# A change to a kernel

A Trainium2 kernel in raw Bass. Each change is traced through the code before it is run; then its result is given, and at the end why.

## The inputs

From the reference program:

~~~python
D_MODEL = 1024
BATCH = 1
SEQ = 128
DEPTH = 1
DEC_BATCH = 1
DEC_SEQ = 512
PAST_LEN = 128
GRID_W = 64
N_HEADS = 8
KV_HEADS = 2
HEAD_DIM = 128
Q_GROUP = N_HEADS // KV_HEADS
ATTN_WIDTH = N_HEADS * HEAD_DIM
KV_WIDTH = KV_HEADS * HEAD_DIM
WINDOW = 128
BLOCK = 128
ROPE_BASE = 10000.0
ROPE_AXIS_FREQS = HEAD_DIM // 4
LRU_WIDTH = 1024
LRU_BLOCKS = 8
LRU_BLOCK_W = LRU_WIDTH // LRU_BLOCKS
LRU_C = 8.0
CONV_W = 4
CONV_PAD_LEFT = 2
PEER_HEADS = 8
N_KEYS = 128
N_EXPERTS = N_KEYS * N_KEYS
PK_DIM = 256
PK_HALF = PK_DIM // 2
PEER_TOPK = 16
PEER_CHUNK = 128
NORM_EPS = 1e-6
NEG_INF = -1e30
IN_COLS = ATTN_WIDTH + 2 * KV_WIDTH + 2 * LRU_WIDTH + 2 * D_MODEL
IN_SPLITS = (ATTN_WIDTH,
             ATTN_WIDTH + KV_WIDTH,
             ATTN_WIDTH + 2 * KV_WIDTH,
             ATTN_WIDTH + 2 * KV_WIDTH + LRU_WIDTH,
             ATTN_WIDTH + 2 * KV_WIDTH + 2 * LRU_WIDTH,
             ATTN_WIDTH + 2 * KV_WIDTH + 2 * LRU_WIDTH + D_MODEL)
~~~

The reference program's inputs, by name, type and shape:

~~~text
x_prompt: float32 [1, 128, 1024]
x_sample: float32 [1, 512, 1024]
c: float32 [1, 1024]
cache_k: float32 [1, 1, 128, 2, 128]
cache_v: float32 [1, 1, 128, 2, 128]
state_h_fwd: float32 [1, 1, 1024]
state_h_bwd: float32 [1, 1, 1024]
c_ctx: float32 [1024]
norm_attn_g: float32 [1, 1024]
norm_ffn_g: float32 [1, 1024]
final_g: float32 [1024]
w_ada: float32 [1, 1024, 6144]
b_ada: float32 [1, 6144]
w_in: float32 [1, 1024, 5632]
attn_sink: float32 [1, 8]
conv_w: float32 [1, 4, 1024]
conv_b: float32 [1, 1024]
lru_w_a: float32 [1, 2, 8, 128, 128]
lru_b_a: float32 [1, 2, 1024]
lru_w_i: float32 [1, 2, 8, 128, 128]
lru_b_i: float32 [1, 2, 1024]
lru_lambda: float32 [1, 2, 1024]
w_attn_o: float32 [1, 1024, 1024]
w_rnn_o: float32 [1, 1024, 1024]
w_out: float32 [1, 1024, 1024]
peer_w_q: float32 [1, 1024, 2048]
peer_keys: float32 [1, 8, 2, 128, 128]
peer_u: float32 [1, 16384, 1024]
peer_v: float32 [1, 16384, 1024]
~~~

## The kernel

This version passes the check below. Parts that the changes do not touch are left out, as marked.

~~~python
from contextlib import ExitStack
import concourse.bass as bass
from concourse import mybir
ALU = mybir.AluOpType
ACT = mybir.ActivationFunctionType
AX_X = mybir.AxisListType.X
F32 = mybir.dt.float32
U32 = mybir.dt.uint32
P = 128
GELU_C = 0.044715
GELU_S = 0.7978845608028654
NEG_BIG = -3.0e38
class Chain:
# ... lines 14 to 19 left out
    def wait(self, n=None):
        self.eng.wait_ge(self.sem, self.n if n is None else n)
# ... lines 22 to 24 left out
def hybrid_step(nc, ins, outs, ada_scratch):
    y_prompt, y_sample, new_k, new_v, new_hf, new_hb = outs
    D = ins["w_in"].shape[1]
    KD = D // P
    HD = ins["cache_k"].shape[-1]
    NKV = ins["cache_k"].shape[-2]
    NH = ins["attn_sink"].shape[-1]
    G = NH // NKV
    KVW = NKV * HD
    LB = ins["lru_w_a"].shape[2]
    HP = ins["peer_keys"].shape[1] * 2
    PH = HP // 2
    NKEY = ins["peer_keys"].shape[3]
    TOPK = 16
    SLOTS = PH * TOPK
    EPS = 1e-6
    SCALE = float(HD) ** -0.5
    TC = 256
# ... lines 43 to 48 left out
    TOK = [ins["x_prompt"].shape[1], ins["x_sample"].shape[1]]
    NT = [n // P for n in TOK]
    CH0 = [0, NT[0]]
    NCH = sum(NT)
    PHASES = (0, 1)
    CTX = TOK[1]
    bank, use, order = {}, {}, []
    bank_uses = [0] * 8
    def unit(key, b):
        bank[key] = b
        bank_uses[b] += 1
        use[key] = bank_uses[b]
        order.append(key)
# ... lines 62 to 72 left out
    assert len(ada_lru) == LB
    for i, n in enumerate(ada_first):
        unit(("ada", n), i % 4)
    unit(("mod",), 4)
    def norm1_units(ph):
        for t in range(NT[ph]):
            for i in range(2):
                unit((ph, "xt", t, i), 2 * (t % 2) + i)
    for ph in PHASES:
        if ph == 0:
            norm1_units(0)
        def gates(j):
            for g in range(4):
                unit((ph, "gate", j, g), 4 + g)
        def output_units(a, o):
            for m in range(KD):
                unit((ph, o, m), 4 + m % 4)
                if m + AHEAD < KD:
                    unit((ph, a, m + AHEAD), m % AHEAD)
        for j in range(LB):
            unit((ph, "xr", j), 2 * (j % 2))
# ... lines 94 to 100 stand in the diff
                gates(j - 1)
# ... lines 102 to 107 stand in the diff
            unit((ph, "kt"), 1)
        for h in range(NH):
            unit((ph, "q", h), 4 + h % G)
        qs = quads(ph)
        for h in range(G):
            unit((ph, "s", qs[0], h), h)
        for i, q in enumerate(qs):
            if i + 1 < len(qs):
                for h in range(G):
                    unit((ph, "s", qs[i + 1], h), h)
            unit((ph, "o", q), 6)
            if i == len(qs) - 1:
                unit((ph, "ga", 0), 0)
            for h in range(G):
                unit((ph, "pt", q, h), 4 + h % 2)
            if i:
                unit((ph, "ot", qs[i - 1]), 7)
        unit((ph, "ga", 1), 1)
        unit((ph, "ot", qs[-1]), 7)
        for m in range(2, AHEAD):
            unit((ph, "ga", m), m)
# ... lines 129 to 137 left out
        h2_units(NT[ph] - 1)
        if ph == 0:
            norm1_units(1)
        ada_after = {3 * i + 3: n for i, n in enumerate(ada_topk)}
        for hp in range(HP):
            unit((ph, "pq", hp), 4 + hp % 2)
            if hp:
                unit((ph, "sc", hp - 1), (hp - 1) % 2)
                if ph == 0 and hp in ada_after:
                    unit(("ada", ada_after[hp]), 2)
        unit((ph, "sc", HP - 1), (HP - 1) % 2)
        if ph == 0:
            unit(("state",), 7)
    WR = 4
    tiles, last_unit = [], {}
    def tile(key, unit_key):
        tiles.append(key)
        last_unit[key] = unit_key
    tile(("keys",), ("keys", HP // 4 - 1))
    for n in ada_first:
        tile(("ada", n), ("ada", n))
    for ph in PHASES:
# ... lines 160 to 165 stand in the diff
                    tile((ph, a, m + AHEAD), (ph, a, m + AHEAD + 1))
        for j in range(0, LB, 2):
            tile((ph, "xr", j), (ph, "xr", j + 1))
            tile((ph, "xg", j), (ph, "xg", j + 1))
            if ph == 0:
                for n in ada_lru[j:j + 2]:
# ... lines 172 to 178 stand in the diff
            tile((ph, "v"), (ph, "kv"))
        for h in range(0, NH, 2):
            tile((ph, "q", h), (ph, "q", h + 1))
        output_tiles("ga", "ao")
        for n in range(D // TC):
            tile((ph, "out", n), (ph, "mix", n, NT[ph] - 1))
        for i in range(0, HP, 2):
            tile((ph, "pq", i), (ph, "pq", i + 1))
# ... lines 187 to 194 stand in the diff
        if key[0] == "ada":
            w, c = ins["w_ada"][0], key[1] * TC
        else:
            ph, what, i = (*key, 0)[:3]
            w_in = ins["w_in"][0]
            w, c = {
                "xr": (w_in, C_XR + i * P), "xg": (w_in, C_XG + i * P),
                "gr": (w_in, C_GR + i * P), "ga": (w_in, C_GA + i * P),
                "k": (w_in, C_K), "v": (w_in, C_V), "q": (w_in, C_Q + i * P),
                "ro": (ins["w_rnn_o"][0], i * P), "ao": (ins["w_attn_o"][0], i * P),
                "out": (ins["w_out"][0], i * TC), "pq": (ins["peer_w_q"][0], i * P),
            }[what]
        return w.rearrange("(k p) n -> p k n", p=P)[:, :, c:c + TC]
    RING = 18
    C1 = CH0[1]
    steps = [[("u", C1)]] + [[("u", c + 1), ("v", c)] for c in range(C1, NCH - 1)] + [[("v", NCH - 1)]]
    DIAGS = 4
    SOFT_LAG = 22
    FRONT_V = SLOTS // 2
    PIECES = PH + 4
    EARLY_SLOTS, EARLY = 6, 36
    EARLY_ROWS = 2
    late_v = SLOTS - FRONT_V
    first_turns = [("u", C1, k) for k in range(EARLY)]
    for i in range(SLOTS - EARLY):
        first_turns.append(("u", C1, EARLY + i))
        n0, n1 = (j * late_v // (SLOTS - EARLY) for j in (i, i + 1))
        first_turns += [("v", 0, FRONT_V + k) for k in range(n0, n1)]
    step_turns = [first_turns] + [[(*step[n % len(step)], n // len(step)) for n in range(len(step) * SLOTS)]
                                  for step in steps[1:]]
    turns = [turn for part in step_turns for turn in part]
    diffs_at, begin = {}, 0
    for step, part in zip(steps, step_turns):
        done = EARLY_ROWS * (2 * PH - 2) if begin == 0 else 0
        if step[0][0] == "u" and step[0][1] + 1 < NCH:
            diffs_at[step[0][1] + 1] = begin + done + (len(part) - done) * PH // PIECES
        begin += len(part)
    u_end = {c: n for n, (table, c, k) in enumerate(turns) if table == "u" and k == SLOTS - 1}
    PIECES = PH + 4
    EARLY_SLOTS, EARLY = 6, 36
    EARLY_ROWS = 2
    late_v = SLOTS - FRONT_V
    first_turns = [("u", C1, k) for k in range(EARLY)]
    for i in range(SLOTS - EARLY):
        first_turns.append(("u", C1, EARLY + i))
        n0, n1 = (j * late_v // (SLOTS - EARLY) for j in (i, i + 1))
        first_turns += [("v", 0, FRONT_V + k) for k in range(n0, n1)]
    step_turns = [first_turns] + [[(*step[n % len(step)], n // len(step)) for n in range(len(step) * SLOTS)]
                                  for step in steps[1:]]
    turns = [turn for part in step_turns for turn in part]
    diffs_at, begin = {}, 0
    for step, part in zip(steps, step_turns):
        done = EARLY_ROWS * (2 * PH - 2) if begin == 0 else 0
        if step[0][0] == "u" and step[0][1] + 1 < NCH:
            diffs_at[step[0][1] + 1] = begin + done + (len(part) - done) * PH // PIECES
        begin += len(part)
    u_end = {c: n for n, (table, c, k) in enumerate(turns) if table == "u" and k == SLOTS - 1}
    taken = {"vector": 0, "tensor": 0}
    by, count_after = [], []
    for table, c, k in turns:
        by.append("tensor" if table == "v" and (c < NCH - 1 or k % 2 == 0) else "vector")
        taken[by[-1]] += 1
        count_after.append(taken[by[-1]])
    slot_of = [n % EARLY_SLOTS for n in range(EARLY)]
    slot_of += [(EARLY_SLOTS + n) % RING for n in range(len(turns) - EARLY)]
    held_before, fills, landings = [], [0] * RING, []
    holder = [None] * RING
    for n, r in enumerate(slot_of):
        held_before.append(holder[r])
        holder[r] = n
        fills[r] += 1
        landings.append(16 * fills[r])
# ... lines 267 to 273 stand in the diff
            return ctx.enter_context(nc.sbuf_tensor(name, shape, dt))
        def sem(name):
            return ctx.enter_context(nc.semaphore(name))
        N1 = TOK[1]
        TILE = KD * TC
        big = sb("big", [P, WR * TILE + 2 * KD * N1])
        w_tile = [big[:, s * TILE:(s + 1) * TILE].rearrange("p (k n) -> p k n", k=KD) for s in range(WR)]
        keys_tile = big[:, slot[("keys",)] * TILE:(slot[("keys",)] + 1) * TILE].rearrange("p (i d) -> p i d", i=HP)
        o_h = WR * TILE
        hT = big[:, o_h:o_h + KD * N1].rearrange("p (k n) -> p k n", k=KD)
        featT = big[:, o_h + KD * N1:o_h + 2 * KD * N1].rearrange("p (k n) -> p k n", k=KD)
        mix_region = sb("mix_region", [P, KD * N1])
        mixT = mix_region[:, :].rearrange("p (k n) -> p k n", k=KD)
        lru_w = mix_region[:, :].rearrange("p (w n e) -> p w n e", w=4, n=LB)
        top_v = mix_region[:, 0:4 * HP * TOPK].rearrange("p (t h k) -> p t h k", t=4, h=HP)
        top_i = mix_region[:, 4 * HP * TOPK:8 * HP * TOPK].bitcast(U32).rearrange("p (t h k) -> p t h k", t=4, h=HP)
        acc = [mix_region[:, (2 + i) * D:(3 + i) * D] for i in range(2)]
        assert 8 * HP * TOPK <= 2 * D
# ... lines 292 to 320 left out
        v_sb = attn[:, at_v:at_cos].rearrange("p (t n) -> p t n", n=KVW)
# ... lines 322 to 331 left out
        gf_row = sb("gf_row", [P, 2, D])
        final_row = sb("final_row", [P, D])
# ... lines 334 to 336 left out
        sp = sb("sp", [P, 8, 2 * LB])
        half_b = sb("half_b", [P, 4 * LB])
        nq = NKV * (NT[0] + NT[1])
        q_max, q_neg, q_dif, q_sum, q_es, q_tot, q_inv = (
            sb(n, [P, nq, G]) for n in ("q_max", "q_neg", "q_dif", "q_sum", "q_es", "q_tot", "q_inv"))
        nrm = sb("nrm", [P, 3 * NCH, 8])
        state = sb("state", [P, 2 * LB])
        state_out = sb("state_out", [2 * LB, P])
        eidx = sb("eidx", [P, NCH, SLOTS], U32)
        gw = sb("gw", [P, NCH, SLOTS])
        iota16 = sb("iota16", [P, TOPK])
        best = sb("best", [P, 3, SLOTS])
        pos = sb("pos", [P, 3, SLOTS], U32)
        sel = sb("sel", [P, 4, SLOTS])
        it_f = sb("it_f", [P, HP, TOPK])
        sred = sb("sred", [P, 2, PH])
        dots = sb("dots", [P, SLOTS])
# ... lines 354 to 359 stand in the diff
        ring += [big[:, i * D:(i + 1) * D] for i in range(WR * TILE // D)]
        ring += [big[:, o_h + KD * N1 + i * D:o_h + KD * N1 + (i + 1) * D] for i in range(KD * N1 // D)]
        assert len(ring) == RING
        late2 = mix_region[:, 2 * D:4 * D].rearrange("p (h n) -> p h n", h=HP)
        late34 = big[:, o_h:o_h + KD * N1].rearrange("p (t h n) -> p t h n", t=2, h=HP)
        psum = [ctx.enter_context(nc.psum_tensor(f"bank{b}", [P, 512], F32)) for b in range(8)]
        def ps(key):
            return psum[bank[key]]
        bank_full = [sem(f"bank_full{b}") for b in range(8)]
        bank_free = [sem(f"bank_free{b}") for b in range(8)]
        tile_full = [sem(f"tile_full{s}") for s in range(WR)]
# ... lines 371 to 392 left out
        row0_in = [sem(f"row0_in{r}") for r in range(RING0)]
        slot0_used, sums0_done = sem("slot0_used"), sem("sums0_done")
# ... lines 395 to 410 left out
        def values_done(eng, Q, h):
            if h >= 2:
                eng.wait_ge(o_part, (G - 1) * Q + h - 1)
            elif Q:
                eng.wait_ge(bank_full[bank[o_units[Q - 1]]], use[o_units[Q - 1]])
        @block.sync
        def _(sp_):
# ... lines 418 to 422 left out
                (V_BA, ins["lru_b_a"].rearrange("o d (r x) -> (o d r) x", x=P)),
                (V_BI, ins["lru_b_i"].rearrange("o d (r x) -> (o d r) x", x=P)),
                (V_CW, ins["conv_w"].rearrange("o d (r x) -> (o d r) x", x=P)),
                (V_CB, ins["conv_b"].rearrange("o (r x) -> (o r) x", x=P)),
                (V_SF, ins["state_h_fwd"].rearrange("b o (r x) -> (b o r) x", x=P)),
                (V_SF + KD, ins["state_h_bwd"].rearrange("b o (r x) -> (b o r) x", x=P)),
            ):
# ... lines 430 to 438 stand in the diff
            load_tile(("keys",))
            sp_.dma_start(cos_sb[:, :], ins["rope_cos"]).then_inc(consts_in, 16)
            sp_.dma_start(sin_sb[:, :], ins["rope_sin"]).then_inc(consts_in, 16)
            sp_.dma_start(mask[:, :, :], ins["mask"].rearrange("p (i n) -> p i n", n=P)).then_inc(consts_in, 16)
            sp_.dma_start(iota16[:, :], ins["iota16"]).then_inc(consts_in, 16)
            sp_.dma_start(sink[:, :], ins["attn_sink"].partition_broadcast(P).rearrange("p o h -> p (o h)")).then_inc(consts_in, 16)
            sp_.dma_start(ktok[:, :], ins["cache_k"][0, 0].rearrange("s h d -> s (h d)")).then_inc(kctx_in, 16)
            sp_.dma_start(v_sb[:, NT[1], :], ins["cache_v"][0, 0].rearrange("s h d -> s (h d)")).then_inc(kctx_in, 16)
            sp_.dma_start(b_ada, ins["b_ada"][0:1, :].partition_broadcast(2).rearrange("p o n -> p (o n)")).then_inc(bada_in, 16)
            sp_.dma_start(ada_late[2], ins["b_ada"][0:1, 2 * D:4 * D].partition_broadcast(2)
                          .rearrange("p o (c n) -> p (o c) n", c=2)).then_inc(bada_in, 16)
            sp_.dma_start(ada_late[5], ins["b_ada"][0:1, 5 * D:6 * D].partition_broadcast(2)).then_inc(bada_in, 16)
            sp_.dma_start(x_all[:, 0:NT[0], :], ins["x_prompt"][0].rearrange("(t p) d -> p t d", p=P)).then_inc(x_in, 16)
            sp_.dma_start(x_all[:, NT[0]:NCH, :], ins["x_sample"][0].rearrange("(t p) d -> p t d", p=P)).then_inc(x_in, 16)
            def load_lru():
                for w, name in enumerate(("lru_w_a", "lru_w_i")):
# ... lines 455 to 461 left out
            sp_.dma_start(ada_scratch[:, 0:2 * D], ada_sb[:, 0:2 * D]).then_inc(ada_saved, 16)
            sp_.wait_ge(ada_saved, 16)
            for ci in range(2):
                sp_.dma_start(mod_rows[2 * KD * ci:2 * KD * (ci + 1), :],
                              ada_scratch[ci, 0:2 * D].rearrange("(r x) -> r x", x=P)).then_inc(mod_in, 16)
            load_tile((0, "xr", 0))
            sp_.wait_ge(ada_ready, len(ada_first))
            sp_.dma_start(ada_scratch[:, 4 * D:5 * D], ada_sb[:, 4 * D:5 * D]).then_inc(ada_saved, 16)
            sp_.wait_ge(ada_saved, 32)
            for ph in PHASES:
                lo = tiles.index((0, "xr", 0)) + 1 if ph == 0 else tiles.index((1, "xr", 0))
                hi = tiles.index((1, "xr", 0)) if ph == 0 else len(tiles)
                for key in tiles[lo:hi]:
                    if key == (1, "xr", 4):
# ... lines 476 to 478 left out
                        sp_.dma_start(ada_scratch[:, 5 * D:6 * D], h2_all[0:2, C1, :]).then_inc(ada_saved, 16)
                        sp_.wait_ge(ada_saved, 64)
                        sp_.dma_start(gf_row[:, 0, :], ada_scratch[0, 5 * D:6 * D].partition_broadcast(P)).then_inc(final_in, 16)
                    if key == (0, "ro", 2):
                        sp_.wait_ge(ada_ready, len(ada_first) + len(ada_lru))
                        sp_.dma_start(ada_scratch[:, 2 * D:4 * D].rearrange("p (c n) -> p c n", c=2), ada_late[2])\
                            .then_inc(ada_saved, 16)
                    if key == (ph, "out", 0):
                        sp_.wait_ge(attn_ready, NKV * sum(NT[:ph + 1]))
                        if ph == 0:
                            sp_.wait_ge(ada_saved, 48)
# ... lines 490 to 495 stand in the diff
                        sp_.dma_start(new_k[0, 0].rearrange("s h d -> s (h d)"), ktok[:, :]).then_inc(saved, 16)
                        sp_.dma_start(new_v[0, 0].rearrange("s h d -> s (h d)"), v_sb[:, 0, :]).then_inc(saved, 16)
                        sp_.wait_ge(saved, 32)
            sp_.wait_ge(sums0_done, 1)
            sp_.dma_start(gf_row[:, 1, :], ada_scratch[1, 5 * D:6 * D].partition_broadcast(P)).then_inc(final_in, 16)
            sp_.dma_start(final_row[:, :], ins["final_g"].partition_broadcast(P)).then_inc(final_in, 16)
            sp_.wait_ge(state_turned, 1)
            sp_.dma_start(new_hf[0, 0].rearrange("(r x) -> r x", x=P), state_out[0:LB, :]).then_inc(saved, 16)
            sp_.dma_start(new_hb[0, 0].rearrange("(r x) -> r x", x=P), state_out[LB:2 * LB, :]).then_inc(saved, 16)
            for c in range(NCH):
                dst = y_prompt[0, c * P:(c + 1) * P, :] if c < NT[0] else y_sample[0, (c - NT[0]) * P:(c - NT[0] + 1) * P, :]
                sp_.wait_ge(y_ready, c + 1)
                sp_.dma_start(dst, x_all[:, c, :]).then_inc(saved, 16)
            sp_.wait_ge(saved, 16 * (4 + NCH))
        @block.tensor
        def _(pe):
            todo = list(order)
            stage = [0]
            def open_unit(key):
                assert todo.pop(0) == key, key
                if use[key] > 1:
                    pe.wait_ge(bank_free[bank[key]], use[key] - 1)
                return ps(key)
            def close_unit(key, last):
                last.then_inc(bank_full[bank[key]], 1)
            def arrived(key):
                pe.wait_ge(tile_full[slot[key]], 16 * fill[key])
                return w_tile[slot[key]]
# ... lines 524 to 537 left out
            for i in range(HP // 4):
                u = open_unit(("keys", i))
                for k in range(4):
                    last = nc.tensor.transpose(u[:, k * P:(k + 1) * P], keys_tile[:, 4 * i + k, :], ident[:, :])
# ... lines 542 to 544 left out
            for kv in range(NKV):
                last = nc.tensor.transpose(u[:, kv * P:(kv + 1) * P], ktok[:, kv * P:(kv + 1) * P], ident[:, :])
# ... lines 547 to 549 left out
            def adaln(n):
                w = arrived(("ada", n))
                u = open_unit(("ada", n))
                for k in range(KD):
                    last = nc.tensor.matmul(u[0:2, 0:TC], cond[:, k, :], w[:, k, :], start=(k == 0), stop=(k == KD - 1))
# ... lines 555 to 561 left out
            for ph in PHASES:
                N = TOK[ph]
                def feature_unit(key, w, col, src, n=N):
                    u = open_unit(key)
                    for k in range(KD):
                        last = nc.tensor.matmul(u[:, 0:n], w[:, k, col:col + P], src[:, k, 0:n],
                                                start=(k == 0), stop=(k == KD - 1))
                    close_unit(key, last)
                def norm1(ph):
                    for t in range(NT[ph]):
                        pe.wait_ge(xn_ready, var1(ph, t) + 1)
                        for i in range(2):
                            u = open_unit((ph, "xt", t, i))
                            for k in range(4):
                                last = nc.tensor.transpose(u[:, k * P:(k + 1) * P],
                                                           xn[t % 2][:, (4 * i + k) * P:(4 * i + k + 1) * P], ident[:, :])
                            close_unit((ph, "xt", t, i), last)
# ... lines 579 to 581 left out
                def gates(j):
                    if j == 0:
                        pe.wait_ge(lru_in, 64 * (ph + 1))
                    pe.wait_ge(xc_ready, LB * ph + j + 1)
                    for g in range(4):
                        d, w = g // 2, g % 2
                        u = open_unit((ph, "gate", j, g))
                        close_unit((ph, "gate", j, g), nc.tensor.matmul(
                            u[:, 0:N], lru_w[:, 2 * w + d, j, :], xc[j % 2][:, 0:N], start=True, stop=True))
                for j in range(LB):
                    wr, wg = arrived((ph, "xr", j - j % 2)), arrived((ph, "xg", j - j % 2))
                    feature_unit((ph, "xr", j), wr, (j % 2) * P, hT)
                    feature_unit((ph, "xg", j), wg, (j % 2) * P, hT)
# ... lines 595 to 608 stand in the diff
                        gates(j - 1)
                gates(LB - 1)
                stage_left()
                def merge_gate(a, m):
                    feature_unit((ph, a, m), arrived((ph, a, m - m % 2)), (m % 2) * P, hT)
                def outputs(a, o):
                    for m in range(KD):
                        feature_unit((ph, o, m), arrived((ph, o, m - m % 2)), (m % 2) * P, featT)
                        if m + AHEAD < KD:
# ... lines 618 to 623 stand in the diff
                    wk_, wv_ = arrived((ph, "k")), arrived((ph, "v"))
                    u = open_unit((ph, "kv"))
                    for w, o in ((wk_, 0), (wv_, KVW)):
                        for k in range(KD):
                            last = nc.tensor.matmul(u[:, o:o + KVW], hT[:, k, 0:P], w[:, k, :],
                                                    start=(k == 0), stop=(k == KD - 1))
                    close_unit((ph, "kv"), last)
                    pe.wait_ge(v_ready, 2)
                    u = open_unit((ph, "kt"))
                    for kv in range(NKV):
                        last = nc.tensor.transpose(u[:, kv * P:(kv + 1) * P], ktok[:, kv * P:(kv + 1) * P], ident[:, :])
                    close_unit((ph, "kt"), last)
                for h in range(0, NH, 2):
                    w = arrived((ph, "q", h))
                    feature_unit((ph, "q", h), w, 0, hT)
                    feature_unit((ph, "q", h + 1), w, P, hT)
                end_stage()
                def window(n):
                    return (0, 0) if ph == 0 else (max(n - 1, 0), min(n + 1, NT[ph] - 1))
                def score_units(q):
# ... lines 644 to 646 left out
                    for h in range(G):
# ... lines 648 to 650 left out
                        last = nc.tensor.matmul(u[:, 0:win], qh, kT[:, kv, lo * P:lo * P + win], start=True, stop=True)
                        if ph:
                            last = nc.tensor.matmul(u[:, win:win + P], qh, kT[:, kv, CTX:CTX + P], start=True, stop=True)
                        close_unit(key, last)
                def turn_values(i):
                    q = qs[i]
                    Q = NKV * CH0[ph] + i
                    pe.wait_ge(o_ready, Q + 1)
                    u = open_unit((ph, "ot", q))
                    for h in range(G):
                        last = nc.tensor.transpose(u[:, h * P:(h + 1) * P], o_sb[Q % 2][:, h * P:(h + 1) * P], ident[:, :])
# ... lines 662 to 664 left out
                for i, q in enumerate(qs):
                    n, kv = q
                    Q = NKV * CH0[ph] + i
# ... lines 668 to 674 left out
                    def values(h):
                        pe.wait_ge(pT_ready[h % 2], G // 2 * Q + h // 2 + 1)
                        for i_, b in enumerate(blocks):
                            last = nc.tensor.matmul(o[:, h * P:(h + 1) * P], pT[h % 2][:, i_ * P:(i_ + 1) * P],
# ... lines 679 to 682 left out
                        else:
                            last.then_inc(o_part, 1)
                    for h in range(G):
# ... lines 686 to 688 left out
                        for i_ in range(len(blocks)):
                            last = nc.tensor.transpose(u[:, i_ * P:(i_ + 1) * P],
# ... lines 691 to 702 left out
                pe.wait_ge(attn_ready, NKV * sum(NT[:ph + 1]))
# ... lines 704 to 706 left out
                def turn_h2(t):
                    pe.wait_ge(xn_ready, var2(ph, t) + 1)
                    for i in range(2):
                        u = open_unit((ph, "h2", t, i))
                        for k in range(4):
                            f = (4 * i + k) * P
                            last = nc.tensor.transpose(u[:, k * P:(k + 1) * P], h2_all[:, CH0[ph] + t, f:f + P], ident[:, :])
                        close_unit((ph, "h2", t, i), last)
                for t in range(NT[ph]):
                    for n in range(D // TC):
# ... lines 717 to 719 left out
                        for k in range(KD):
                            last = nc.tensor.matmul(u[:, 0:TC], mixT[:, k, t * P:(t + 1) * P], w[:, k, :],
# ... lines 722 to 729 left out
                def scores(hp):
                    pe.wait_ge(pq_ready, HP * ph + hp + 1)
                    u = open_unit((ph, "sc", hp))
                    for t in range(NT[ph]):
                        last = nc.tensor.matmul(u[:, t * P:(t + 1) * P], pq_sb[hp % 2][:, t * P:(t + 1) * P],
# ... lines 735 to 746 left out
                if ph == 0:
                    pe.wait_ge(state_ready, 2 * LB)
# ... lines 749 to 751 left out
            for turn, (table, c, k) in enumerate(turns):
# ... lines 753 to 758 left out
                pe.wait_ge(row_in[r], landings[turn])
                for i in range(2):
                    last = nc.tensor.matmul(psum[2 * (c % 2) + i][:, :], diag[:, (n - 1) % DIAGS, :],
                                            ring[r][:, i * 512:(i + 1) * 512], start=(k == first_by_tensor[c]), stop=(k == last_by_tensor[c]))
                last.then_inc(row_used["tensor"], 1)
# ... lines 764 to 766 left out
        def _(act):
            chain = Chain(act, act_chain)
            stage = [0]
            def full(key):
                act.wait_ge(bank_full[bank[key]], use[key])
                return ps(key)
# ... lines 773 to 777 left out
            def run(out, in_, func, **kw):
                return nc.scalar.activation(out, in_, func, **kw)
# ... lines 780 to 782 left out
            run(silu_t[:, :], vcols[:, 0:2 * KD], ACT.Tanh, scale=0.5).then_inc(silu_half, 1)
            act.wait_ge(lam_abs, 1)
            run(sp[:, 1, :], sp[:, 0, :], ACT.Exp, scale=-1.0).then_inc(lam_exp, 1)
# ... lines 786 to 788 left out
            act.drain().then_inc(bank_free[bank[("kctx",)]], 1)
            act.drain().then_inc(bank_free[bank[("vcols",)]], 1)
            end_stage()
            def soft(c):
                act.wait_ge(bestdiff, c + 1)
                run(best[:, 1, :], best[:, 1, :], ACT.Exp).then_inc(soft_ready, 1)
            def gelu_dots(c):
                act.wait_ge(dots_ready, c + 1)
                run(gel[:, :], dots[:, :], ACT.Square).then_inc(gsq_ready, 1)
                act.wait_ge(gcub_ready, c + 1)
                run(gel[:, :], gel[:, :], ACT.Tanh, scale=GELU_C * GELU_S).then_inc(gt_ready, 1)
            def final(c):
                act.wait_ge(fvar_ready, c + 1)
                run(nrm[:, 2 * NCH + c, 2:3], nrm[:, 2 * NCH + c, 1:2], ACT.Sqrt).then_inc(fstd_ready, 1)
            for ph in PHASES:
                N = TOK[ph]
                def norm1(ph):
                    for t in range(NT[ph]):
                        v = var1(ph, t)
                        act.wait_ge(var_ready, v + 1)
                        run(nrm[:, v, 2:3], nrm[:, v, 1:2], ACT.Sqrt).then_inc(std_ready, 1)
                    for t in range(NT[ph]):
                        for i in range(2):
                            u = full((ph, "xt", t, i))
                            for k in range(4):
                                f = 4 * i + k
                                last = run(hT[:, f, t * P:(t + 1) * P], u[:, k * P:(k + 1) * P], ACT.Identity,
                                           scale=mod_a[:, ph, f:f + 1], bias=mod_b[:, ph, f:f + 1])
                            last.then_inc(bank_free[bank[(ph, "xt", t, i)]], 1)
# ... lines 818 to 820 left out
                def gelu_in(j):
                    u = full((ph, "xg", j))
                    run(featT[:, j, 0:N], u[:, 0:N], ACT.Square).then_inc(sq_ready, 1)
                    act.wait_ge(cub_ready, LB * ph + j + 1)
                    run(featT[:, j, 0:N], featT[:, j, 0:N], ACT.Tanh, scale=GELU_C * GELU_S).then_inc(gtanh_ready, 1)
                gelu_in(0)
                for j in range(LB):
# ... lines 828 to 838 stand in the diff
                        u = full((ph, "gate", j, 2 * d))
                        run(lt[d][:, 0:N], u[:, 0:N], ACT.Tanh, scale=0.5,
                            bias=half_b[:, d * LB + j:d * LB + j + 1]).then_inc(bank_free[bank[(ph, "gate", j, 2 * d)]], 1)
                        u = full((ph, "gate", j, 2 * d + 1))
                        run(lti[d][:, 0:N], u[:, 0:N], ACT.Tanh, scale=0.5,
                            bias=half_b[:, (2 + d) * LB + j:(2 + d) * LB + j + 1])\
                            .then_inc(bank_free[bank[(ph, "gate", j, 2 * d + 1)]], 1)
                    for d in range(2):
                        i = d * LB + j
                        act.wait_ge(bank_free[bank[(ph, "gate", j, 2 * d + 1)]], use[(ph, "gate", j, 2 * d + 1)])
                        chain.mark(run(lth[d][:, 0:N], lt[d][:, 0:N], ACT.Tanh, scale=sp[:, 7, i:i + 1], bias=sp[:, 7, i:i + 1]))
                        chain.mark(run(la[d][:, 0:N], lt[d][:, 0:N], ACT.Exp, scale=sp[:, 5, i:i + 1], bias=sp[:, 5, i:i + 1]))
                        run(le[d][:, 0:N], lt[d][:, 0:N], ACT.Exp, scale=sp[:, 6, i:i + 1], bias=sp[:, 6, i:i + 1])\
                            .then_inc(e2_ready, 1)
                    for d in range(2):
# ... lines 854 to 859 stand in the diff
                        if m >= 2:
                            act.wait_ge(mix_ready, i - 1)
                        u = full((ph, a, m))
                        chain.link(run(wk(2 + m % 2)[:, 0:N], u[:, 0:N], ACT.Tanh, scale=0.5))
                        act.drain().then_inc(bank_free[bank[(ph, a, m)]], 1)
                        act.drain().then_inc(rg_ready, 1)
                merge("gr", 0)
                if ph == 0:
                    u = full((ph, "kt"))
                    chain.link(run(kT[:, :, 0:P], u[:, 0:KVW].rearrange("p (h s) -> p h s", h=NKV), ACT.Identity))
                    act.drain().then_inc(bank_free[bank[(ph, "kt")]], 1)
                    for h in range(NH):
                        u = full((ph, "q", h))
                        run(featT[:, h, 0:N], u[:, 0:N], ACT.Identity).then_inc(bank_free[bank[(ph, "q", h)]], 1)
# ... lines 874 to 877 left out
                def width(n):
                    return P if ph == 0 else (min(n + 1, NT[ph] - 1) - max(n - 1, 0) + 2) * P
                def exps(i):
                    Q = NKV * CH0[ph] + i
                    W = width(qs[i][0])
                    act.wait_ge(neg_ready, Q + 1)
                    run(q_es[:, Q, :], q_dif[:, Q, :], ACT.Exp).then_inc(act_chain, 1)
# ... lines 885 to 890 left out
                for i, q in enumerate(qs):
                    n, kv = q
                    Q = NKV * CH0[ph] + i
                    W = width(n)
                    for h in range(G):
                        u = full((ph, "pt", q, h))
                        values_done(act, Q, h)
                        run(pT[h % 2][:, 0:W], u[:, 0:W], ACT.Identity).then_inc(pT_ready[h % 2], 1)
                        act.wait_ge(pT_ready[h % 2], G // 2 * Q + h // 2 + 1)
                        act.drain().then_inc(bank_free[bank[(ph, "pt", q, h)]], 1)
                    if i + 1 < len(qs):
                        exps(i + 1)
                    for j in ([i - 1] if i else []) + ([i] if i == len(qs) - 1 else []):
                        q = qs[j]
                        u = full((ph, "ot", q))
                        run(featT[:, q[1] * G:(q[1] + 1) * G, q[0] * P:(q[0] + 1) * P],
                            u[:, :].rearrange("p (h s) -> p h s", h=G), ACT.Identity).then_inc(attn_ready, 1)
                        act.drain().then_inc(bank_free[bank[(ph, "ot", q)]], 1)
                end_stage()
                merge("ga", KD)
                for t in range(NT[ph] + 1):
                    if t < NT[ph]:
                        v = var2(ph, t)
                        act.wait_ge(var_ready, v + 1)
                        run(nrm[:, v, 2:3], nrm[:, v, 1:2], ACT.Sqrt).then_inc(std_ready, 1)
                    for i in range(2 if t else 0):
                        u = full((ph, "h2", t - 1, i))
                        run(featT[:, 4 * i:4 * i + 4, (t - 1) * P:t * P], u[:, :].rearrange("p (k s) -> p k s", k=4),
                            ACT.Identity).then_inc(bank_free[bank[(ph, "h2", t - 1, i)]], 1)
# ... lines 920 to 922 left out
                def spread(hp):
# ... lines 924 to 926 left out
                    run(scores_now[hp % 2], u[:, 0:P], ACT.Identity).then_inc(score_ready, 1)
                    run(late2[:, hp, :], u[:, P:2 * P], ACT.Identity)
                    run(late34[:, :, hp, :], u[:, 2 * P:4 * P].rearrange("p (t n) -> p t n", t=2), ACT.Identity)\
                        .then_inc(bank_free[bank[(ph, "sc", hp)]], 1)
                for hp in range(HP):
                    u = full((ph, "pq", hp))
                    if hp >= 2:
                        s = (ph, "sc", hp - 2)
                        act.wait_ge(bank_full[bank[s]], use[s])
                    chain.link(run(pq_sb[hp % 2][:, 0:N], u[:, 0:N], ACT.Identity))
                    act.drain().then_inc(bank_free[bank[(ph, "pq", hp)]], 1)
# ... lines 938 to 945 left out
            def diags(t0, t1):
                for turn in range(t0, t1):
                    table, c, k = turns[turn]
# ... lines 949 to 953 left out
                    run(diag[:, n % DIAGS, :], ident[:, :], ACT.Identity, scale=gw[:, c, k:k + 1]).then_inc(diag_ready, 1)
            soft(C1)
            first = 0
            for step, part in zip(steps, step_turns):
                v_chunk = [c for table, c in step if table == "v"]
                u_chunk = [c for table, c in step if table == "u"]
                for c in v_chunk:
                    act.wait_ge(gw_ready, c - C1 + 1)
# ... lines 962 to 977 left out
        def _(dve):
# ... lines 979 to 982 left out
            def full(key):
                dve.wait_ge(bank_full[bank[key]], use[key])
                return ps(key)
            def free(key):
                dve.drain().then_inc(bank_free[bank[key]], 1)
# ... lines 988 to 1032 left out
            def add_bias(n):
# ... lines 1034 to 1040 left out
                V.tensor_tensor(out, u[0:2, 0:TC], bias, ALU.add).then_inc(ada_ready, 1)
# ... lines 1042 to 1054 left out
            def serve(n):
                for _ in range(n):
                    s_ = served[0]
                    if s_ is None or s_ == SLOTS + FRONT_V or (s_ == SLOTS and not gelu0[0]):
                        return
                    r = s_ % RING0
                    dve.wait_ge(row0_in[r], 16 * (s_ // RING0 + 1))
                    if s_ < SLOTS:
                        V.tensor_tensor_reduce(ring0[r], ring0[r], h2_all[:, 0, :], 1.0, 0.0, ALU.mult, ALU.add,
                                               dots[:, s_:s_ + 1]).then_inc(slot0_used, 1)
                    else:
                        a_, w_ = acc0[s_ % 2], gw[:, 0, s_ - SLOTS:s_ - SLOTS + 1]
                        if s_ < SLOTS + 2:
                            V.tensor_scalar(a_, ring0[r], w_, None, ALU.mult).then_inc(slot0_used, 1)
                        else:
                            dve.wait_ge(slot0_used, RING0 + s_ - 1)
                            V.scalar_tensor_tensor(a_, ring0[r], w_, a_, ALU.mult, ALU.add).then_inc(slot0_used, 1)
                    served[0] += 1
            next_turn = [0]
            def rows(n):
                for turn in range(next_turn[0], next_turn[0] + n):
                    table, c, k = turns[turn]
# ... lines 1077 to 1079 left out
                    if table == "u":
                        dve.wait_ge(row_in[r], landings[turn])
                        V.tensor_tensor_reduce(ring[r], ring[r], h2_all[:, c, :], 1.0, 0.0, ALU.mult, ALU.add,
                                               dots[:, k:k + 1]).then_inc(row_used["vector"], 1)
                    else:
                        a_ = acc[k // 2 % 2]
                        if k >= 4:
                            dve.wait_ge(row_used["vector"], count_after[turn - 4])
                        dve.wait_ge(row_in[r], landings[turn])
# ... lines 1089 to 1091 left out
            def gelu_dots(c):
                if c == 0:
                    serve(SLOTS)
                    dve.wait_ge(slot0_used, RING0 + SLOTS)
# ... lines 1096 to 1184 left out
            for ph in PHASES:
                N = TOK[ph]
                def norm1(ph):
                    for t in range(NT[ph]):
                        v = var1(ph, t)
                        if t >= 2:
                            u = (ph, "xt", t - 2, 1)
                            dve.wait_ge(bank_full[bank[u]], use[u])
# ... lines 1193 to 1208 left out
                def conv(j):
# ... lines 1210 to 1213 left out
                    if j >= 2:
                        s = (ph, "gate", j - 2, 3)
                        dve.wait_ge(bank_full[bank[s]], use[s])
# ... lines 1217 to 1235 left out
                for j in range(LB):
# ... lines 1237 to 1255 left out
                    if ph == 0:
                        V.tensor_copy(state[:, j:j + 1], lt[0][:, N - 1:N]).then_inc(state_ready, 1)
                        V.tensor_copy(state[:, LB + j:LB + j + 1], lt[1][:, 0:1]).then_inc(state_ready, 1)
# ... lines 1259 to 1281 left out
                if ph == 0:
                    u = full((ph, "kv"))
                    V.tensor_copy(ktok[:, :], u[:, 0:KVW]).then_inc(v_ready, 1)
                    V.tensor_copy(v_sb[:, 0, :], u[:, KVW:2 * KVW]).then_inc(v_ready, 1)
# ... lines 1286 to 1294 left out
                def soft(q):
                    n = q[0]
                    kv = q[1]
                    Q = NKV * CH0[ph] + quads(ph).index(q)
# ... lines 1299 to 1317 left out
                for i, q in enumerate(qs):
                    Q = NKV * CH0[ph] + i
# ... lines 1320 to 1322 left out
                    serve(4)
# ... lines 1324 to 1326 left out
                    u = full((ph, "o", q))
                    if Q >= 2:
                        prev = ot_units[Q - 2]
                        dve.wait_ge(bank_full[bank[prev]], use[prev])
                    V.tensor_tensor(o_sb[Q % 2].rearrange("p (h d) -> p h d", h=G),
                                    u[:, :].rearrange("p (h d) -> p h d", h=G),
                                    q_inv[:, Q, :].unsqueeze(2).to_broadcast([P, G, P]), ALU.mult).then_inc(o_ready, 1)
                    dve.wait_ge(o_ready, Q + 1)
                    free((ph, "o", q))
                    serve(2)
# ... lines 1337 to 1342 stand in the diff
                    c = CH0[ph] + t
                    for n in range(D // TC):
                        u = full((ph, "mix", n, t))
                        x = x_all[:, c, n * TC:(n + 1) * TC]
                        link(V.scalar_tensor_tensor(mix_tmp[:, 0:TC], u[:, 0:TC], 0.5, gate_row[:, n * TC:(n + 1) * TC],
                                                    ALU.mult, ALU.mult))
                        free((ph, "mix", n, t))
                        link(V.tensor_tensor(x, x, mix_tmp[:, 0:TC], ALU.add))
                        serve(2)
                    if ph and t == 1:
                        serve(2 * SLOTS)
                        dve.wait_ge(slot0_used, RING0 + SLOTS + FRONT_V)
# ... lines 1355 to 1391 left out
                if ph == 0:
                    routed(0)
                    dve.drain().then_inc(slot0_used, RING0)
# ... lines 1395 to 1412 left out
            for step, part in zip(steps, step_turns):
# ... lines 1414 to 1425 left out
                for table, c in step:
                    if table == "u":
                        dve.wait_ge(row_used["vector"], count_after[u_end[c]])
# ... lines 1429 to 1439 left out
        def _(pool):
# ... lines 1441 to 1444 left out
            pool.wait_ge(head_ready, PH)
            for n in range(SLOTS + FRONT_V):
                r = n % RING0
                pool.wait_ge(slot0_used, n + 1)
                fetch("u" if n < SLOTS else "v", 0, n % SLOTS, ring0[r], row0_in[r])
            pool.wait_ge(slot0_used, RING0 + SLOTS + FRONT_V)
            for turn, (table, c, k) in enumerate(turns):
                r, before = slot_of[turn], held_before[turn]
                if table == "u" and k % TOPK == 0:
                    pool.wait_ge(head_ready, PH * c + k // TOPK + 1)
# ... lines 1455 to 1474 left out
    before = np.where(k >= q, 0.0, -1e30).astype(np.float32)
    after = np.where(k <= q, 0.0, -1e30).astype(np.float32)
# ... lines 1477 to 1483 left out
def kernel(**inputs):
# ... lines 1485 to 1492 left out
    for name, a in given.items():
        arrays[f"in_{name}_dram"] = a
        ins[name] = nc.dram_tensor(f"in_{name}_dram", a.shape, _mybir.dt.from_np(a.dtype), kind="ExternalInput").ap()
    for i, (shape, dtype) in enumerate(_OUTS):
        dt = _mybir.dt.from_np(_np.dtype(dtype))
        outs.append(nc.dram_tensor(f"out_{i}_dram", shape, dt, kind="ExternalOutput").ap())
# ... lines 1499 to 1502 left out
~~~

## The check

Each version is built for the chip and then run in the instruction-level simulator with its race detector on. The run must end, and the outputs must be finite and agree with the reference within bounds. A version can fail by a data race, a semaphore race, a deadlock, NaN or inf, wrong values, a read of memory that it has not written, or a refusal by the build. The simulator fills memory that was never written with NaN and refuses most reads of bytes that still belong to an earlier tile.

## Change 1, to the kernel above

~~~diff
--- before.py
+++ after.py
@@ -94,7 +94,6 @@
             unit((ph, "xg", j), 2 * (j % 2) + 1)
             if ph and j >= LB - NKV:
                 unit((ph, "k", j - LB + NKV), 2 * ((j + 1) % 2))
-                unit((ph, "v", j - LB + NKV), 2 * ((j + 1) % 2) + 1)
             if ph == 0:
                 unit(("ada", ada_lru[j]), 7)
             if j:
@@ -102,6 +101,9 @@
         gates(LB - 1)
         for m in range(AHEAD):
             unit((ph, "gr", m), m % AHEAD)
+        if ph:
+            for i in range(NT[1] // 2):
+                unit((ph, "v", i), 4 + i)
         output_units("gr", "ro")
         if ph == 0:
             unit((ph, "kv"), 0)
@@ -160,6 +162,8 @@
         def output_tiles(a, o):
             for m in range(0, AHEAD, 2):
                 tile((ph, a, m), (ph, a, m + 1))
+            if ph and a == "gr":
+                tile((ph, "v"), (ph, "v", NT[1] // 2 - 1))
             for m in range(0, KD, 2):
                 tile((ph, o, m), (ph, o, m + 1))
                 if m + AHEAD < KD:
@@ -172,7 +176,6 @@
                     tile(("ada", n), ("ada", n))
         if ph:
             tile((ph, "k"), (ph, "k", NKV - 1))
-            tile((ph, "v"), (ph, "v", NT[1] // 2 - 1))
         output_tiles("gr", "ro")
         if ph == 0:
             tile((ph, "k"), (ph, "kv"))
@@ -187,8 +190,14 @@
             for hp in (i, i + 1):
                 if ph == 0 and hp in ada_after:
                     tile(("ada", ada_after[hp]), ("ada", ada_after[hp]))
-    slot = {key: i % WR for i, key in enumerate(tiles)}
-    fill = {key: i // WR + 1 for i, key in enumerate(tiles)}
+    WR1 = 3
+    slot, fill, fills_of, in_slot, tile_before = {}, {}, [0] * WR, [None] * WR, {}
+    n0, n1 = tiles.index((1, "xr", 0)), tiles.index((1, "out", D // TC - 1))
+    for i, key in enumerate(tiles):
+        b = i % WR if i < n0 else (i - n0) % WR1 if i < n1 else WR1 if i == n1 else (i - n1 - 1) % WR
+        fills_of[b] += 1
+        slot[key], fill[key], tile_before[key] = b, fills_of[b], in_slot[b]
+        in_slot[b] = key
     def tile_source(key):
         if key == ("keys",):
             return ins["peer_keys"][0].rearrange("h t n d -> n (h t) d")
@@ -267,7 +276,8 @@
     last_by_tensor = {c: k for (table, c, k), b in zip(turns, by) if b == "tensor"}
     first_by_tensor = {c: SLOTS - len([1 for (_, c_, _), b in zip(turns, by) if b == "tensor" and c_ == c])
                        if c == 0 else 0 for c in last_by_tensor}
-    RING0 = 5
+    RING0 = 7
+    FRONT_ROWS = SLOTS + FRONT_V
     assert NT[0] == 1
     with ExitStack() as ctx:
         def sb(name, shape, dt=F32):
@@ -354,6 +364,7 @@
         gel = sb("gel", [P, SLOTS])
         ring0_more = sb("ring0_more", [P, 2, D])
         ring0 = [h2_all[:, c, :] for c in range(C1 + 1, NCH)] + [ring0_more[:, i, :] for i in range(2)]
+        ring0 += [big[:, WR1 * TILE + i * D:WR1 * TILE + (i + 1) * D] for i in range(2)]
         assert len(ring0) == RING0
         acc0 = [gf_row[:, 1, :], final_row[:, :]]
         ring = [attn[:, i * D:(i + 1) * D] for i in range(4)] + [ring0_more[:, i, :] for i in range(2)]
@@ -430,9 +441,8 @@
                 sp_.dma_start(vrows[r0:r0 + src.shape[0], :], src).then_inc(vrows_in, 16)
             sp_.dma_start(ident[:, :], ins["ident"]).then_inc(consts_in, 16)
             def load_tile(key):
-                i = tiles.index(key)
-                if i >= WR:
-                    u = last_unit[tiles[i - WR]]
+                if tile_before[key] is not None:
+                    u = last_unit[tile_before[key]]
                     sp_.wait_ge(bank_full[bank[u]], use[u])
                 dst = keys_tile if key == ("keys",) else w_tile[slot[key]]
                 sp_.dma_start(dst, tile_source(key)).then_inc(tile_full[slot[key]], 16)
@@ -490,6 +500,8 @@
                         for row, c in ((gate_row, 2), (scale_row, 4), (shift_row, 3)):
                             sp_.dma_start(row, ada_scratch[ph, c * D:(c + 1) * D].partition_broadcast(P)).then_inc(rows_in, 16)
                         sp_.dma_start(ffn_row, ins["norm_ffn_g"][0].partition_broadcast(P)).then_inc(rows_in, 16)
+                    if key == tiles[n1]:
+                        sp_.wait_ge(slot0_used, RING0 + FRONT_ROWS)
                     load_tile(key)
                     if key == (0, "ga", 0):
                         sp_.wait_ge(v_ready, 2)
@@ -595,14 +607,6 @@
                     if ph and j >= LB - NKV:
                         i = j - LB + NKV
                         feature_unit((ph, "k", i), arrived((ph, "k")), i * P, hT)
-                        wv_ = arrived((ph, "v"))
-                        u = open_unit((ph, "v", i))
-                        for t in range(2):
-                            for k in range(KD):
-                                last = nc.tensor.matmul(u[:, t * KVW:(t + 1) * KVW],
-                                                        hT[:, k, (2 * i + t) * P:(2 * i + t + 1) * P], wv_[:, k, :],
-                                                        start=(k == 0), stop=(k == KD - 1))
-                        close_unit((ph, "v", i), last)
                     if ph == 0:
                         adaln(ada_lru[j])
                     if j:
@@ -618,6 +622,15 @@
                             merge_gate(a, m + AHEAD)
                 for m in range(AHEAD):
                     merge_gate("gr", m)
+                for i in range(NT[1] // 2 if ph else 0):
+                    wv_ = arrived((ph, "v"))
+                    u = open_unit((ph, "v", i))
+                    for t in range(2):
+                        for k in range(KD):
+                            last = nc.tensor.matmul(u[:, t * KVW:(t + 1) * KVW],
+                                                    hT[:, k, (2 * i + t) * P:(2 * i + t + 1) * P], wv_[:, k, :],
+                                                    start=(k == 0), stop=(k == KD - 1))
+                    close_unit((ph, "v", i), last)
                 others_left()
                 outputs("gr", "ro")
                 if ph == 0:
@@ -828,11 +841,6 @@
                     B = LB * ph + j
                     if j + 1 < LB:
                         gelu_in(j + 1)
-                    i = j + 1 - (LB - NKV)
-                    if ph and 0 <= i < NKV:
-                        u = full((ph, "v", i))
-                        run(v_sb[:, 2 * i:2 * i + 2, :], u[:, :].rearrange("p (t n) -> p t n", t=2), ACT.Identity)\
-                            .then_inc(bank_free[bank[(ph, "v", i)]], 1)
                     if j:
                         act.wait_ge(lru_done, B)
                     for d in range(2):
@@ -854,6 +862,10 @@
                         act.wait_ge(w_ready, 2 * B + d + 1)
                         run(le[d][:, 0:N], le[d][:, 0:N], ACT.Sqrt, scale=0.25).then_inc(root_ready, 1)
                 end_stage()
+                for i in range(NT[1] // 2 if ph else 0):
+                    u = full((ph, "v", i))
+                    run(v_sb[:, 2 * i:2 * i + 2, :], u[:, :].rearrange("p (t n) -> p t n", t=2), ACT.Identity)\
+                        .then_inc(bank_free[bank[(ph, "v", i)]], 1)
                 def merge(a, j0):
                     for m in range(KD):
                         i = 2 * KD * ph + j0 + m
@@ -1337,6 +1349,7 @@
                 end_stage()
                 serve(16)
                 merge("ga", "ao", KD)
+                serve(2 * SLOTS)
                 dve.wait_ge(rows_in, 64 * (ph + 1))
                 link(V.scalar_tensor_tensor(scale_row, scale_row, 1.0, ffn_row, ALU.add, ALU.mult))
                 for t in range(NT[ph]):
~~~

### Trace

1. The diff, in order:
   - Units: `(1,"v",i)` moves from the xr/xg loop (banks 3 and 1) to after gr 0..3, on banks 4 and 5.
   - Tiles: `(1,"v")` moves after gr 0/gr 2.
   - Slots: phase 1 rotates over three w_tile slots; `(1,"out",3)` takes slot 3; `tile_before` replaces `tiles[i - WR]`.
   - `RING0` goes 5 to 7; two rows at `big[6144:8192]` join `ring0`; two `row0_in` semaphores are added.
   - SP waits `slot0_used` >= RING0 + FRONT_ROWS before out 3.
   - PE moves the v matmuls; ACT moves the v copies after `end_stage()`.
   - DVE adds `serve(2 * SLOTS)` after `merge("ga", "ao", KD)`.

2. Sizes: D=1024, KD=8, TILE=8*256=2048, NT=[1,4], NCH=5, C1=1, SLOTS=128, FRONT_V=64, FRONT_ROWS=192. The old ring0 is h2_all chunks 2,3,4 plus two `ring0_more` rows, 5. Slot 3 spans big 6144..8191, exactly two rows of 1024, so `len(ring0)` is 7 and the assertion holds. No SBUF is added.

3. Does PE open units in the declared order? Declared: gates(7), gr 0..3, v0, v1, ro 0... PE: `gates(LB - 1)`, `stage_left()`, `merge_gate("gr", m)` for the leading m, v0, v1, `others_left()`, `outputs`. The assertion on `todo.pop(0)` is met. In the j loop the order is xr, xg, k, gates on both sides.

4. Bank counts. v0 opens bank 4 after gate (7,0) is freed, v1 bank 5 after gate (7,1); both are ACT increments issued before ACT's `end_stage()`. Each v unit increments `bank_free` once, on its own ACTIVATE. ro 0 then waits for `use-1` on bank 4, which is v0's increment. Banks 1 and 3 lose one unit and its single increment alike. Counts stay level.

5. Is `v_sb` written before PE reads it, now that the copy comes after `end_stage()`? The ro 0 open needs the v0 increment, ro 1 the v1 increment, and both are attached to the copies. PE passes them before any q or score unit, so before `values(h)`. The copies write the same two-block ranges as before, covering blocks 0..3; block 4 remains the cache value.

6. Could the stage hand-over make a cycle? PE gives `stage_left()` before gr and v, and the v matmuls need only tile v and gate banks. `others_left()` comes after them, and ACT's v reads come after its own `end_stage()`. The stage helpers' bodies are left out; even if ACT's call waits for PE and DVE to leave, PE has already left and DVE's recurrence does not need v. No loop appears.

7. Three-slot rotation, phase 1: xr0→0, xg0→1, xr2→2, xg2→0, xr4→1, xg4→2, xr6→0, xg6→1, k→2, gr0→0, gr2→1, v→2, ro0→0, gr4→1, ro2→2, gr6→0, ro4→1, ro6→2. This takes AHEAD=4, as banks m%AHEAD beside 4+m%4 suggest; its definition is left out.
   - First trip: xg2 waits xr unit 1, which PE issues before `gates(0)`.
   - j=6: xr6, xg6 and k are held together in 0, 1, 2; k waits xg unit 5, done.
   - v waits k unit 1; gr4 waits gr unit 3; ro2 waits v unit 1, which precedes `outputs`; gr6 waits ro unit 1 and is first used after ro unit 2.
   Every awaited unit lies before the first use of the new tile.

8. Does the slower loading trap the second `load_lru`? PE waits `lru_in` 128 in gates(0) at j=1. The block at key `(1, "xr", 4)` is partly left out. If the load sits there, SP must first load xg2, which needs xr unit 1 only; that precedes gates(0). It closes.

9. Rest of the rotation: q0→0, q2→1, q4→2, q6→0, ga0→1, ga2→2, ao0→0, ga4→1, ao2→2, ga6→0, ao4→1, ao6→2, out0→0, out1→1, out2→2, out3→3. out2 waits ao unit 7. The four out tiles are resident together. pq0→0, pq2→1, pq4→2, pq6→3 wait the final mix unit of their slot. Since `tile_before` is recorded per slot, `fill` matches the number of DMAs per `tile_full`, and only one is in flight per slot.

10. Who owns slot 3 when Pool first gathers there? Its last phase 0 tile is read by PE before the final score unit. DVE increments `slot0_used` by 7 only after `routed(0)` and a drain, which needs those scores. Pool waits 1 for n=0. SP puts no phase 1 tile there before out 3. Old reads precede the gather.

11. Ring arithmetic: n=7 waits 8, meaning row 0 served; n=191 waits 192, so 185 rows served, 0..184, and row 184 is the previous holder of 191%7=2. The v accumulate at s waits 7+s-1, so row s-2, same accumulator, has finished. The total is 7+192=199, exactly SP's value, and each row was served after its `row0_in`. Thus the out 3 DMA follows both the gathers and DVE's in-place accesses.

12. Can the wait for 199 deadlock? `serve` returns at 128 unless `gelu0[0]` is set, and mix (3,0) needs out 3. Where is `gelu_dots(0)` called? The DVE call is left out. ACT's code from the end of the quad loop through merge and the h2 loop is printed and holds no gelu. ACT's call cannot follow the h2 loop: DVE at t=1 already requires all 192 rows, while ACT would need later variances. So ACT's call comes by the attention section, in order, and waits `dots_ready`; DVE needs ACT's attention results to continue. Hence DVE reaches its call by attention too, which precedes the new `serve(2 * SLOTS)`.

13. That serve call then runs through row 191. Pool depends on DVE only, and merge "ga" needs tiles SP issued before out 3. The later `rows_in` wait is fed at key out 0, also before the SP block. In phase 0 `served[0]` is still None as far as the stopping line shows, so the call returns. The t=1 wait is already met.

14. Late ring rows over `big` wait in left-out Pool lines; the last four pq tiles cover slots 0..3 under the new map, so any per-slot or final-unit wait still names the last reader.

15. Forecast: the riskiest new access is the gather into slot 3 against out 3's load, closed by the 199 wait, with the early full `serve` keeping that wait from stalling. The remaining doubt is in unprinted stage and gelu lines. A pass is expected.

Verdict before the run: it passes the check (chance of passing: 86 in 100).

### Result

The version deadlocked.

~~~text
DeadlockException: Deadlock detected!
simulate(): machine quiescent with 10 timeline(s) still parked — deadlock:
  Core 0: DVE waits for PE, PE waits for SP, SP waits for DVE.
  Core 0: DVE is stuck at I-8868 (Max, kernel.py:1178): bank_full1 (Sem101) is 25 and must be >= 26. PE I-1615 (Matmult, kernel.py:747) would add 1, but comes 10 instructions after I-1604, where PE is stuck; 30 more instructions would add to it.
  Core 0: PE is stuck at I-1604 (EventSemaphore, just before kernel.py:579): tile_full0 (Sem116) is 256 and must be >= 272. SP I-225 (DMACopy, kernel.py:448) would add 16, but comes 1 instruction after I-224, where SP is stuck; 13 more instructions would add to it.
  Core 0: SP is stuck at I-224 (EventSemaphore, just before kernel.py:448): slot0_used (Sem193) is 0 and must be >= 199. DVE I-9055 (Drain, just before kernel.py:1229) would add 7, but comes 100 instructions after I-8868, where DVE is stuck; 192 more instructions would add to it.
  Core 0: PL is stuck at I-13412 (EventSemaphore, just before kernel.py:1456): head_ready (Sem197) is 5 and must be >= 8. DVE I-8917 (Drain, just before kernel.py:1178) would add 1, but comes 26 instructions after I-8868, where D
~~~

## Trying a fix

SP waits for `slot0_used` >= 199 with the value at 0, and the load behind that wait is the one that takes `tile_full0` to the 272 PE needs. 272 = 16 * 17 is slot 0's fill 17: with `i % WR`, tile index 64. `(1, "out", 3)` would go to slot 3. The change sets `n1` to that tile's index, but the later `n0, n1 = (j * late_v // (SLOTS - EARLY) ...)` rebinds it; its last pass gives 92 * 64 // 92 = 64. So `if key == tiles[n1]:` fires in phase 0, while DVE is still producing the scores' results that precede its increment by 7. PE, SP and DVE form the circle. The message is cut in Pool's entry. The slot map was built before the rebinding, so only the guard must name its tile directly; no other printed line reads the stale `n1`.

~~~diff
--- before.py
+++ after.py
@@ -501,5 +501,5 @@
                             sp_.dma_start(row, ada_scratch[ph, c * D:(c + 1) * D].partition_broadcast(P)).then_inc(rows_in, 16)
                         sp_.dma_start(ffn_row, ins["norm_ffn_g"][0].partition_broadcast(P)).then_inc(rows_in, 16)
-                    if key == tiles[n1]:
+                    if key == (1, "out", D // TC - 1):
                         sp_.wait_ge(slot0_used, RING0 + FRONT_ROWS)
                     load_tile(key)
~~~

The guard now fires only before the load of `(1, "out", 3)` into slot 3, so SP delivers tile 64 and the rest of phase 0. DVE can then add its 7 and serve the 192 rows, reaching 199. The slot and fill maps are unchanged. The remaining risk is a hidden second wait: `serve(2 * SLOTS)` after the merge stops at 128 rows unless `gelu0[0]` is set by then, and the lines that set it are left out. A pass is the likelier outcome. Chance of passing: 84 in 100.

The patched version passed the check.

The pass confirms that naming the tile in the guard removes the circle and that the 199 wait can be met before `(1, "out", 3)`; the patched version was not run on a chip. This cures the fault and gives up nothing of the change. The lines that set `gelu0[0]` are left out, but the pass shows that it is set in time: `serve` stops at 128 rows without it, and the count could then not go past 135. The twice-printed loop still rebinds `n0, n1`, so separate names in the slot map would guard later uses.

## Why change 1 failed

A function body in Python is one scope, and a name read inside a nested function gives the binding that stands when the read runs. The unpacking of `n0, n1` sits in a plain `for` loop, not in a comprehension, so it rebinds the `n1` that the SP block later reads. Before the change no printed guard read `n1` after that loop. A chip would hang too: the Trainium skill's page on debugging hangs lists unsatisfiable semaphore waits as a cause.

The trace in hindsight. Step 1 already puts the SP wait "before out 3", and steps 11 to 13 and 15 build on it, without following the name `n1` from its binding to SP's use. Step 11 says "Thus the out 3 DMA follows both the gathers and DVE's in-place accesses"; in the failing version the wait stood at a phase 0 tile, and SP never reached out 3. Step 12 asks "Can the wait for 199 deadlock?" but examines it at the wrong tile. Step 15 calls the risk "closed by the 199 wait" and inherits the error. The slot assignments were computed before the rebinding and were not at fault.

Step 12's placing of the gelu call was an inference from printed waits. The deadlock came too early to test it; the patched version's pass agrees with it.

To carry over. When a change binds a short name such as `n1` in a long builder function and reads it much later, search the lines between for another binding and evaluate the name at its point of use, before arguing about the wait it guards.
